# A change to a kernel

A Trainium2 kernel in raw Bass. Each change is traced through the code before it is run; then its result is given, and at the end why.

## The inputs

From the reference program:

~~~python
D_MODEL = 1024
BATCH = 1
SEQ = 256
DEPTH = 2
N_MIXERS = 2
N_ATTN_LAYERS = (DEPTH + 1) // 2
N_SSM_LAYERS = DEPTH // 2
HEAD_DIM = 64
N_HEADS = D_MODEL // (2 * HEAD_DIM)
Q_BLOCK = 128
REL_BUCKETS = 32
REL_MAX_DIST = 128
GROUP_CH = 16
GROUPS = D_MODEL // GROUP_CH
SSM_STATE = 64
SSM_CHUNK = 128
D_FF = 2816
FFN_RESIDUAL = 0.5
PLE_DIM = 256
N_NORMS = 8
RMS_EPS = 1e-6
NEG_INF = -1e30
DEPTH_2 = 1
N_Q_HEADS = 8
N_KV_HEADS = 2
WINDOW = 128
ATT_BLOCK = 128
N_BUCKETS = 32
MAX_DISTANCE = 128
REC_HEADS = 4
REC_KEY_DIM = 128
REC_VAL_DIM = 128
REC_CHUNK = 64
EPS = 1e-6
ATT_Q_W = N_Q_HEADS * HEAD_DIM
ATT_KV_W = N_KV_HEADS * HEAD_DIM
REC_K_W = REC_HEADS * REC_KEY_DIM
REC_V_W = REC_HEADS * REC_VAL_DIM
IN_W = ATT_Q_W + 2 * ATT_KV_W + 2 * REC_K_W + 2 * REC_V_W + 2 * D_MODEL
_drawn_inputs = setup_inputs
def setup_inputs(seed=0):
    out = dict(first_inputs(seed))
    for name, value in second_inputs(seed + 1).items():
        if name != "x":
            out[name + "_2"] = value
    return out
def setup_inputs(seed=0):
    import zlib
    import numpy as np
    out = dict(_drawn_inputs(seed))
    spreads = {}
    factors = {'ssm_lam_re': 64.0,
     'ssm_b_re': 2.856,
     'ssm_b_im': 2.865,
     'ssm_c_re': 2.846,
     'ssm_c_im': 2.875,
     'ssm_b_glu': 8.0,
     'rel_bias_2': 3.139,
     'norm_ffn1_2': 6.564,
     'norm_mix_2': 4.636,
     'attn_sinks_2': 64.0,
     'rec_norm_2': 34.198,
     'norm_ffn2_2': 6.859,
     'norm_ple_2': 64.0,
     'w_ple_gate_2': 2.921}
    for name, (base, spread) in spreads.items():
        noise = np.random.default_rng([zlib.crc32(name.encode()), seed]).standard_normal(out[name].shape)
        drawn = base * np.exp(spread * noise) if base else spread * noise
        out[name] = __import__('jax').numpy.asarray(drawn.astype(out[name].dtype))
    for name, factor in factors.items():
        out[name] = (out[name] * factor).astype(out[name].dtype)
    return out
~~~

## The kernel

This version passes the check below. Parts that the changes do not touch are left out, as marked.

~~~python
import math
from contextlib import ExitStack
import numpy as np
import concourse.bass as bass
from concourse import mybir
D = 1024
S = 256
FF = 2816
NF = FF // 128
U = 2048
HU = U // 2
NRAW = 2
# ... lines 13 to 15 left out
NCH = 64
T = 4
# ... lines 18 to 31 left out
LINEARS = ("ffn0", "v0", "v2", "v3", "wo", "ffn1", "proj0", "gate0", "ffn2", "glu1", "glu2", "ffn3", "proj1", "gate1", "ffn4",
           "w_out", "ffn5", "proj2", "gate2")
BEFORE = ("", "ffn0", "wo", "ffn1", "gate0", "ffn2", "glu2", "ffn3", "gate1", "ffn4", "w_out", "ffn5", "gate2")
BOTH = (0, 1, 0, 1, 0, 1, 0, 1)
ORDER = (0, 0, 1, 0, 1, 1) + BOTH
ORDER_GATED = (0, 0, 1, 1, 0, 1) + BOTH
# ... lines 38 to 43 stand in the diff
    j = f // 2
    return FFN_AT[n] + (8 + 6 * j if j < NF // 2 - 1 else 64) + f % 2
LAST = {f"ffn{n}": down_at(n, NF - 1) for n in range(6)}
LAST.update(v0=ATTN_AT + 3, v2=ATTN_AT + 17, v3=ATTN_AT + 23, wo=ATTN_AT + 31, glu1=GLU_AT + 7, glu2=GLU_AT + 15, w_out=MIX_AT + 53)
LAST.update({f"proj{i}": PLE_AT[i] + 1 for i in range(3)})
# ... lines 49 to 55 left out
def counts(per):
# ... lines 57 to 59 left out
    return lambda k, h, i=None: base[k] + h * per[k] + (per[k] if i is None else i + 1)
N_SQ1 = [0 if k not in POST else 1 if k in GATED else 2 for k in range(N_SET)]
n_sq_first = counts([n + 2 for n in N_SQ1])
def n_sq(k, h, i=None):
# ... lines 64 to 66 left out
    i = n + 1 if i is None else i
# ... lines 68 to 78 left out
    def wait_ge(self, s, n):
        if self.seen.get(id(s), 0) < n:
            self.seen[id(s)] = n
            self.e.wait_ge(s, n)
class Weave:
# ... lines 84 to 87 left out
    def fill(self, n=1):
        while n and self.tasks:
            t = self.tasks.pop(0)
            if next(t, t) is not t:
# ... lines 92 to 103 left out
def program(nc, w, rows, cols, pT, b1c, ssm_s, ssm_b, ssm_c, ssm_cc, oh, idn, eo, x, out, scr):
    f32, f32r, i32 = mybir.dt.float32, mybir.dt.float32r, mybir.dt.int32
    ALU, ACT, AX = mybir.AluOpType, mybir.ActivationFunctionType, mybir.AxisListType
    MUL, ADD, SUB, MAX, BYP = ALU.mult, ALU.add, ALU.subtract, ALU.max, ALU.bypass
    ctx = ExitStack()
    with ctx:
# ... lines 110 to 137 left out
        PS = ctx.enter_context(nc.psum_tensor("PS", [128, 8, 512], f32))
# ... lines 139 to 183 left out
        s_turn, s_rho, s_e1, s_rot, s_dec, s_sc, s_c0, s_k0, s_k5, s_wT, s_xr, m_gg, m_Sv, m_av2, m_sf = (
            sem(n) for n in ("s_turn", "s_rho", "s_e1", "s_rot", "s_dec", "s_sc", "s_c0", "s_k0", "s_k5", "s_wT", "s_xr", "m_gg", "m_Sv", "m_av2", "m_sf"))
        s_vc, s_gc, s_sin, s_zc, s_zk, s_sp, s_kp, s_kb, s_wt, s_wl, s_cst = (
            sem(n) for n in ("s_vc", "s_gc", "s_sin", "s_zc", "s_zk", "s_sp", "s_kp", "s_kb", "s_wt", "s_wl", "s_cst"))
        s_ga, s_gv, s_u, s_uv, s_z0, s_in, s_st, s_ys, s_gelu, s_ghi, s_glo, s_z1, s_z2, s_sig = (
            sem(n) for n in ("s_ga", "s_gv", "s_u", "s_uv", "s_z0", "s_in", "s_st", "s_ys", "s_gelu", "s_ghi", "s_glo",
# ... lines 190 to 241 left out
        kb = cut(32 * T * 32).rearrange("p (i v n) -> p i v n", i=32, v=T)
# ... lines 243 to 260 left out
        uS = xn.rearrange("p h (i n) -> p h i n", i=32)
# ... lines 262 to 269 left out
        zc = stat()
# ... lines 271 to 331 left out
        def sync(sp):
# ... lines 333 to 341 left out
            def row(i):
                sp.dma_start(gr[:, i % 2, :], rows[i:i + 1, :].to_broadcast([128, D])).then_inc(s_row[i % 2], 16)
# ... lines 344 to 379 left out
            sp.dma_start(snkt[:, :], ssm_s[3].to_broadcast([128, 8])).then_inc(l_snk, 16)
            bias_in(0)
            bias_out(0)
            sp.dma_start(lv, ssm_s[2].to_broadcast([128, 256])).then_inc(l_lam, 16)
# ... lines 384 to 421 left out
        def gpsimd(g):
            q = Waits(g)
            ms_n, own = [0], [0]
            def rstd(ms, r, ss, n, scale, eps, done):
                ms_n[0] += 1
                if n == 0:
                    g.tensor_scalar(ms, ss[:, 0:1], ss[:, 1:2], eps, ADD, ADD).then_inc(s_ms, 1)
                elif scale is None:
                    g.tensor_scalar(ms, ss[:, 0:1], eps, None, ADD).then_inc(s_ms, 1)
                else:
                    g.tensor_scalar(ms, ss, scale, eps, MUL, ADD).then_inc(s_ms, 1)
# ... lines 433 to 446 left out
            def link(i, done=s_gc):
                if done is s_gc:
                    own[0] += 1
                return i.then_inc(done, 1)
            def after_own():
                q.wait_ge(s_gc, own[0])
# ... lines 453 to 455 left out
            def tables():
# ... lines 457 to 466 left out
                for v in range(T):
# ... lines 468 to 476 left out
                    for k in range(2):
                        for i in range(2):
                            r = slice(64 * i, 64 * i + 64)
                            g.tensor_copy(cst[r, k, :, v, 16 * i:16 * i + 16], o[k][r]).then_inc(s_cst, 1)
                    xx = o
            def turns():
# ... lines 483 to 487 left out
                while m < NCH:
                    n = min(m, NCH - 1 - m)
                    o, b, t = slice(m + 1, m + 1 + n), slice(1, 1 + n), r_tmp[:, :, 0:n]
                    rm, im_ = (a[:, :, m:m + 1].to_broadcast([128, 32, n]) for a in (re, im))
                    for d, l, r, op in ((re[:, :, o], re[:, :, b], rm, MUL), (t, im[:, :, b], im_, MUL), (re[:, :, o], re[:, :, o], t, SUB),
                                        (im[:, :, o], re[:, :, b], im_, MUL), (t, im[:, :, b], rm, MUL), (im[:, :, o], im[:, :, o], t, ADD)):
                        after_own()
                        link(g.tensor_tensor(d, l, r, op))
                    m *= 2
                after_own()
                link(g.tensor_copy(im[:, :, 0:1], im[:, :, 0:1]), s_rot)
# ... lines 499 to 520 left out
        def scalar(a):
            q = Waits(a)
            bg, ahead = Weave(), Ahead()
            def use(v):
                for u in ahead.upto(v):
# ... lines 526 to 528 left out
                    a.activation(whi[:, u % NSPLIT, :], raw[:, u // 2 % NRAW, u % 2 * HU:u % 2 * HU + HU], ACT.Copy).then_inc(s_hi, 1)
# ... lines 530 to 567 left out
            def evict_hi(k, h):
                if k == STORED:
                    return
                if k == PLACED:
                    b = (4, 6)[h]
# ... lines 573 to 581 stand in the diff
                    p = PS[:, tr_bank(k, h, kq), :].rearrange("p (k t) -> p k t", k=4)
                    a.activation(xhi[:, 4 * kq:4 * kq + 4, 128 * h:128 * h + 128], p, ACT.Copy).then_inc(s_xhi, 1)
            def none(k, h):
                pass
            steps = (none, squares, none, squares2, none, evict_hi, none)
            def settle(k, hooks={}):
                take_turns(k, steps, hooks)
            def ffn(n):
                def up(f):
# ... lines 591 to 603 left out
                    a.activation(hhi[:, f % 4, :], hf[:, f % 2, :], ACT.Copy).then_inc(s_hhi, 1)
# ... lines 605 to 612 left out
            def ple_start(layer):
                q.wait_ge(l_pr, 16 * layer + 16)
                a.activation(phi[:, 0:2, :], pr_t, ACT.Copy).then_inc(s_phi, 1)
            def ple(layer):
                k = (3, 7, 11)[layer]
                v0 = LAST[f"proj{layer}"] - 1
                def projected():
                    for h in range(2):
# ... lines 621 to 624 left out
                        a.activation(prj[:, h, :], flat(4 + 2 * h), ACT.Copy).then_inc(s_prj, 1)
# ... lines 626 to 643 left out
            def turned_weights(h):
# ... lines 645 to 647 left out
                a.activation(turned(aTs[h % 2]), in128(PS[:, o_bank(h), 0:384]), ACT.Copy).then_inc(a_aT, 1)
# ... lines 649 to 655 left out
            def head_hi(h):
                q.wait_ge(a_xt, h + 1)
                a.activation(o_place[h][0], PS[:, o_bank(h), 0:S], ACT.Copy).then_inc(a_oh, 1)
            def query_key(h):
                b = 4 + h % 2
                q.wait_ge(s_used, ATTN_AT + QK_AT[h] + 2)
                a.activation(turned(q_t[:, h, :]), in128(PS[:, b, 0:S]), ACT.Copy, scale=0.125)
                a.activation(k_t[:, h, :], PS[:, b, S:2 * S], ACT.Copy).then_inc(s_qk, 1)
            def values(name, bank, cols, out):
                for h in range(2):
# ... lines 666 to 669 left out
                    a.activation(vv[:, h, out], PS[:, bank + h, cols], ACT.Copy).then_inc(s_vv, 1)
            def attention():
# ... lines 672 to 684 left out
                values("v0", 0, slice(0, 512), slice(0, 512))
                for j in range(4, 30):
                    if j == 18:
                        values("v2", 2, slice(0, 256), slice(512, 768))
                    if j == 24:
                        values("v3", 2, slice(256, 512), slice(768, 1024))
# ... lines 691 to 706 left out
            def inputs_():
# ... lines 708 to 710 left out
                for s in range(T - 1, -1, -1):
# ... lines 712 to 715 left out
                    q.wait_ge(s_wt, T - s)
                    for k in range(2):
                        for i in range(2):
                            r = slice(64 * i, 64 * i + 64)
                            e = a.activation(cst[r, k, :, s, 16 * i:16 * i + 16], o[k][r], ACT.Copy)
                    e.then_inc(s_sp, 1)
                    yield
            def tables():
                for _ in range(6):
                    yield
                for i in range(2):
                    P = slice(16 * i, 16 * i + 16)
# ... lines 728 to 732 left out
                    for tau in range(1, T):
                        for s in range(T - tau):
                            r = 32 * (T - 1 - tau)
                            e = a.activation(kb[32 * s:32 * s + 32, P, s + tau, :], kp[r:r + 32], ACT.Copy)
                        if tau == T - 1:
# ... lines 738 to 740 left out
                    for s in range(T - 1):
                        e = a.activation(kb[32 * s:32 * s + 32, P, s, :], kb[96:128, P, T - 1, :], ACT.Copy)
                    e.then_inc(s_kb, 1)
                    yield
                for i in range(0, 32, 2):
                    q.wait_ge(s_wT, i // 2 + 1)
                    a.activation(wl[:, i:i + 2, :, :], PS[:, 7, :].rearrange("p (i k n) -> p i k n", i=2, k=2), ACT.Copy).then_inc(s_wl, 1)
                    yield
            def s5():
                use(GLU_AT)
                for m in range(2):
                    q.wait_ge(s_sc, 2 * m)
                    q.wait_ge(s_rho, 1)
                    r = rho[:, 16 * m:16 * m + 16][:, :, None]
                    if m == 0:
                        a.activation(decay[:, :, 0:1], r, ACT.Copy, scale=0.0)
# ... lines 757 to 763 stand in the diff
                        d, p = gelu_place(m, vj)
                        a.activation(d, p, ACT.Copy).then_inc(s_ga, 1)
                    q.wait_ge(s_ga, (16, 24)[m])
                    if m:
                        q.wait_ge(s_gv, 8)
                    f = slice(4 * m, 4 * m + 4)
                    d = xhi[:, f, :].rearrange("p c (n v) -> p c n v", v=T)
                    a.activation(d, yg[:, f, :].rearrange("p c (v n) -> p c n v", v=T), ACT.Copy).then_inc(s_ghi, 1)
# ... lines 772 to 778 left out
            def mixers():
# ... lines 780 to 795 left out
                def later():
                    while "B" not in done:
                        yield
                    for h in range(2):
                        yield
                        q.wait_ge(m_kt, h + 1)
                        a.activation(khT[:, h, :], PS[:, 2, :], ACT.Copy).then_inc(m_kT, 1)
                        yield
                    for c in range(7):
                        yield
                        if c == 0:
                            q.wait_ge(m_s, 1)
                            a.activation(stt[:, 0, :], PS[:, 2, :], ACT.Copy).then_inc(m_S, 1)
# ... lines 809 to 813 left out
                    for k in range(2):
                        r = slice(32 * k, 32 * k + 32)
                        e = a.activation(aT[r, :, r], A3[r], ACT.Copy)
                    e.then_inc(m_at, 1)
                    for b in range(2):
                        yield
                        q.wait_ge(m_o, b + 1)
                        for h in range(4):
                            f = slice(128 * h, 128 * h + 128)
# ... lines 823 to 832 left out
                def sliding():
                    for j in range(4):
# ... lines 835 to 852 left out
                        for i in range(2):
                            e = a.activation(turned(w_TT[:, i, :]), in128(PS[:, 6 + i, 0:384]), ACT.Copy)
# ... lines 855 to 858 left out
                        a.activation(hhi[:, j, :], PS[:, 6, 0:S], ACT.Copy).then_inc(a_oh, 1)
# ... lines 860 to 867 left out
                for j in range(2):
                    q.wait_ge(s_used, pair())
                    a.activation(qq[:, 2 * j:2 * j + 2, :], two(4 + n % 2), ACT.Copy)
                    a.activation(gg[:, 2 * j:2 * j + 2, :], two(4 + n % 2), ACT.Copy).then_inc(m_q, 1)
                    n += 1
                bg.add(recurrence())
                for j in range(2):
                    q.wait_ge(s_used, pair())
                    a.activation(turned(flat4(aq[:, 2 * j:2 * j + 2, :])), in128(PS[:, 4 + n % 2, :]), ACT.Copy).then_inc(m_aq, 1)
# ... lines 877 to 879 left out
                a.activation(ak, PS[:, 4 + n % 2, 0:S], ACT.Copy).then_inc(m_ak, 1)
# ... lines 881 to 883 left out
                a.activation(av, PS[:, 4 + n % 2, 0:S].rearrange("p (h n) -> p h n", h=2), ACT.Copy).then_inc(m_av, 1)
# ... lines 885 to 891 left out
                for h in range(2):
                    a.activation(ii[:, h, :], PS[:, h, :], ACT.Copy).then_inc(m_ii, 1)
# ... lines 894 to 912 left out
                a.activation(xhi[:, 0:4, :], gg, ACT.Copy).then_inc(m_rhi, 1)
                for j in range(8):
# ... lines 915 to 917 left out
                    if j < 6:
                        q.wait_ge(m_mg, j + 1)
                        a.activation(m_place[j][0], sgm[j][:, 0, :], ACT.Copy).then_inc(m_phi, 1)
                q.wait_ge(s_used, v0[0])
                for j in (6, 7):
                    q.wait_ge(m_mg, j + 1)
                    a.activation(m_place[j][0], sgm[j][:, 0, :], ACT.Copy).then_inc(m_phi, 1)
# ... lines 925 to 950 left out
        def vector(v):
            q = Waits(v)
            bg, ahead = Weave(), Ahead()
            own = [0]
            def use(u0):
                for u in ahead.upto(u0):
# ... lines 957 to 959 left out
                    v.tensor_tensor(wlo[:, u % NSPLIT, :], src, hi.bitcast(f32), SUB).then_inc(s_lo, 1)
# ... lines 961 to 975 left out
            def link(i, done=s_vc):
                if done is s_vc:
                    own[0] += 1
                return i.then_inc(done, 1)
            def after_own():
                q.wait_ge(s_vc, own[0])
# ... lines 982 to 1011 left out
            def add_x(k, h):
# ... lines 1013 to 1028 left out
                for f in (LO, HI):
                    v.scalar_tensor_tensor(X[:, h, f], src[:, f], by, X[:, h, f], MUL, ADD).then_inc(s_X, 1)
# ... lines 1031 to 1035 left out
                for f in (LO, HI):
                    v.scalar_tensor_tensor(xn[:, h, f], X[:, h, f], r2[k][h], g2[:, f], MUL, MUL).then_inc(s_xn, 1)
            def place_u(k, h):
                if k != PLACED:
                    return
                b = (4, 6)[h]
# ... lines 1042 to 1050 stand in the diff
                for kq in range(2):
                    q.wait_ge(s_xhi, n_ev(k, h, kq))
                    p = PS[:, tr_bank(k, h, kq), :].rearrange("p (k t) -> p k t", k=4)
                    f = (slice(None), slice(4 * kq, 4 * kq + 4), slice(128 * h, 128 * h + 128))
                    v.tensor_tensor(xlo[f], p, xhi[f].bitcast(f32), SUB).then_inc(s_xlo, 1)
            def none(k, h):
                pass
            steps = (gate_or_high, times_g, add_x, none, norm, place_u, evict_lo)
            def ffn(n):
                def up(f):
# ... lines 1061 to 1068 left out
                    v.tensor_tensor(hlo[:, f % 4, :], hf[:, f % 2, :], hhi[:, f % 4, :].bitcast(f32), SUB).then_inc(s_hlo, 1)
# ... lines 1070 to 1077 left out
            def ple_start(layer):
                q.wait_ge(s_phi, layer + 1)
                v.tensor_tensor(plo[:, 0:2, :], pr_t, phi[:, 0:2, :].bitcast(f32), SUB).then_inc(s_plo, 1)
# ... lines 1081 to 1099 left out
            def biased(h):
# ... lines 1101 to 1106 left out
                v.tensor_tensor(sc, PS[:, 6:8, 0:384], big[0][:, 2 * h:2 * h + 2, :], ADD).then_inc(a_add, 1)
# ... lines 1108 to 1110 left out
            def weighted(h):
# ... lines 1112 to 1122 left out
                for c, (l, z) in enumerate(RNG):
                    q.wait_ge(a_rc, 4 * h + 3 + c)
                    e = v.scalar_tensor_tensor(at[:, l:z], pr[:, 0, l:z], s["rc"][:, c:c + 1], pr[:, 1, l:z], MUL, SUB)
                e.then_inc(a_at, 1)
            def head_normed(h):
                s, vc = a_s[h], slice(128 * h, 128 * h + 128)
# ... lines 1129 to 1133 left out
            def head_lo(h):
                hi, lo = o_place[h]
                q.wait_ge(a_oh, h + 1)
                v.tensor_tensor(lo, PS[:, o_bank(h), 0:S], hi.bitcast(f32), SUB).then_inc(a_ol, 1)
            def attention():
# ... lines 1139 to 1150 left out
                for j in range(4, 30):
                    heads(j)
                    half_unit(ATTN_AT + j)
                    if j == 6:
# ... lines 1155 to 1158 left out
                        v.tensor_reduce(lam[:, 0:2], lp.rearrange("p (a b) -> p a b", a=2), AX.X, ADD).then_inc(s_lam, 1)
                    if j == 8:
                        q.wait_ge(s_lexp, 1)
                        v.tensor_tensor(lam[:, 2:3], le[:, 0:1], le[:, 1:2], SUB).then_inc(s_lam, 1)
                        q.wait_ge(s_lam, 4)
                        v.tensor_scalar(lam[:, 3:4], lam[:, 2:3], 0.2, None, ADD).then_inc(s_lam, 1)
# ... lines 1165 to 1173 left out
            def small_exp(dst, src):
# ... lines 1175 to 1186 left out
                for i in range(6, -1, -1):
                    tt(p, p, r, MUL)
                    ts(p, p, c[i], None, ADD, BYP)
                    yield
                ts(kf, kf, 127.0, 8388608.0, ADD, MUL)
                after_own()
                link(v.tensor_copy(ki, kf))
                tt(dst, p, ki.bitcast(f32), MUL)
                yield
            def scalars():
# ... lines 1197 to 1203 left out
                ts(z_t1, z_psi, MAGIC, MAGIC, ADD, SUB)
                tt(z_t1, z_psi, z_t1, SUB, s_turn)
                ts(z_t2, z_psi, 0.25, None, ADD, BYP)
                ts(z_den, z_t2, MAGIC, MAGIC, ADD, SUB)
                tt(z_den, z_t2, z_den, SUB, s_turn)
# ... lines 1209 to 1211 left out
                tt(z_th, z_th, z_psi, ADD)
                after_own()
                link(v.reciprocal(z_th, z_th))
# ... lines 1215 to 1218 left out
                tt(z_t1, z_t1, z_t2, SUB)
# ... lines 1220 to 1224 left out
                tt(rot[:, 0, :, 1], z_psi, z_den, SUB, s_e1)
# ... lines 1226 to 1233 left out
                ts(z_t2, z_ar, 1.0, None, SUB, BYP)
# ... lines 1235 to 1237 left out
                tt(z_qr, z_qr, z_t1, ADD)
# ... lines 1239 to 1242 left out
                tt(z_qi, z_qi, z_t1, SUB)
                tt(z_qi, z_qi, z_th, MUL)
                yield
            def inputs_():
# ... lines 1247 to 1251 left out
                for s in range(T - 1, -1, -1):
                    o = (s_wa, s_wb)[s % 2]
                    zr, zi = (e[:, :, None].to_broadcast([128, 32, 16]) for e in z)
                    if s + 2 < T:
                        q.wait_ge(s_sp, T - s - 2)
                    if s < T - 1:
                        q.wait_ge(s_wt, T - 1 - s)
                    for d, l, r, op, done in ((o[0], xx[0], zr, MUL, s_vc), (s_t1, xx[1], zi, MUL, s_vc), (o[0], o[0], s_t1, SUB, s_vc),
                                              (o[1], xx[0], zi, MUL, s_vc), (s_t1, xx[1], zr, MUL, s_vc), (o[1], s_t1, o[1], ADD, s_wt)):
# ... lines 1261 to 1264 left out
            def tables():
# ... lines 1266 to 1270 left out
                for i in range(2):
                    P = slice(16 * i, 16 * i + 16)
# ... lines 1273 to 1276 left out
                    tt(dd[96:128], idt[96:128, None, 96:128].to_broadcast([32, 16, 32]), dsk[96:128, P, None].to_broadcast([32, 16, 32]), MUL)
                    for _ in range(9):
                        yield
                    q.wait_ge(s_kp, i + 1)
                    q.wait_ge(s_zk, 1)
                    tt(kb[96:128, P, T - 1, :], kp[96:128], dd[96:128], ADD, s_k0)
                    yield
                    for _ in range(4):
                        yield
# ... lines 1286 to 1292 stand in the diff
                    f = slice(4 * m, 4 * m + 4)
                    hi, lo = (a[:, f, :].rearrange("p c (n v) -> p c n v", v=T) for a in (xhi, xlo))
                    y = yg[:, f, :].rearrange("p c (v n) -> p c n v", v=T)
                    v.tensor_tensor(lo, y, hi.bitcast(f32), SUB).then_inc(s_glo, 1)
                for m in range(2):
                    t, b = (a.rearrange("p k i n -> p i k n") for a in (chunk[m], turn_b[m]))
                    f, i16 = slice(1, NCH), slice(16 * m, 16 * m + 16)
# ... lines 1300 to 1313 stand in the diff
                    q.wait_ge(s_dec, m + 1)
                    for k in range(2):
                        flat_ = [a.rearrange("p i n -> p (i n)") for a in (turn_b[m][:, k], decay, chunk[m][:, k])]
                        v.tensor_tensor_scan(*flat_, 0.0, MUL, ADD).then_inc(s_sc, 1)
                    q.wait_ge(s_sc, 2 * m + 2)
                    if m == 0:
                        v.tensor_tensor(t, b, co, MUL).then_inc(s_st, 1)
                        q.wait_ge(s_st, 1)
# ... lines 1322 to 1333 stand in the diff
                for vj in range(8, 16):
                    d, p = gelu_place(1, vj)
                    v.tensor_copy(d, p).then_inc(s_gv, 1)
                low(1)
                linear("glu1", 8)
                g = row_in(ROW_GLU[0])
                for h in range(2):
# ... lines 1341 to 1344 left out
                    v.tensor_tensor(z1[:, h, :], flat(2 * h), g, ADD).then_inc(s_z1, 1)
                linear("glu2", 8, tail=2)
                g = row_in(ROW_GLU[1])
                for h in range(2):
# ... lines 1349 to 1352 left out
                    v.tensor_tensor(xn[:, h, :], flat(4 + 2 * h), g, ADD).then_inc(s_z2, 1)
                take_turns(6, steps)
            def mixers():
# ... lines 1356 to 1360 left out
                def recurrence():
# ... lines 1362 to 1376 left out
                    scan_step(v.tensor_tensor_scan(bq, d0, d1, 0.0, MUL, ADD))
# ... lines 1378 to 1387 left out
                    scan_step(v.tensor_tensor_scan(khf[:, ::-1], d0[:, ::-1], d1[:, ::-1], 0.0, MUL, ADD))
# ... lines 1389 to 1402 left out
                    v.tensor_tensor(half_(khf, 0), half_(khf, 0), f16[:, :, 1:2].to_broadcast([128, 32, 16]), MUL).then_inc(m_kb, 1)
                    yield
                    v.tensor_tensor(half_(bq, 1), half_(bq, 1), f16[:, :, 0:1].to_broadcast([128, 32, 16]), MUL).then_inc(m_kb, 1)
                    done.add("B")
                    yield
                    for s in range(15, -1, -1):
# ... lines 1409 to 1413 left out
                        v.tensor_tensor(c5(pp[i])[:, :, s:16], c5(gg)[:, :, s:16], c5(kq)[:, :, s:s + 1].to_broadcast([128, 64, n]), MUL).then_inc(m_pp, 1)
                        if s:
                            q.wait_ge(m_pp, k + 1)
                            v.tensor_tensor(c5(gg)[:, :, s:16], c5(gg)[:, :, s:16], c5(fq)[:, :, s:s + 1].to_broadcast([128, 64, n]), MUL).then_inc(m_gg, 1)
                        yield
                    done.add("A")
                def later():
# ... lines 1421 to 1424 left out
                    for c in range(7):
                        yield
                        if c:
# ... lines 1428 to 1434 left out
                            for h in range(4):
                                f = slice(128 * h, 128 * h + 128)
                                v.scalar_tensor_tensor(stt[:, c % 2, f], stt[:, (c - 1) % 2, f], fin[:, 8 * h + c:8 * h + c + 1],
                                                       PS[:, 2, f], MUL, ADD).then_inc(m_Sv, 1)
# ... lines 1439 to 1466 left out
                def sliding():
                    for j in range(4):
# ... lines 1469 to 1474 left out
                        v.scalar_tensor_tensor(w_s, PS[:, 6:8, 0:384], 0.125, big[1][:, j::4, :], MUL, ADD).then_inc(a_add, 1)
# ... lines 1476 to 1486 left out
                        v.tensor_tensor(es, sink, mx, SUB).then_inc(w_nm, 1)
                        yield
                        q.wait_ge(a_exp, 8 + j + 1)
                        v.tensor_tensor(dn, sm, es, ADD).then_inc(w_dn, 1)
# ... lines 1491 to 1493 left out
                        for c, (l, z) in enumerate(RNG):
                            v.tensor_tensor(w_pr[:, :, l:z], w_pr[:, :, l:z], dn[:, :, c:c + 1].to_broadcast([128, 2, z - l]), MUL).then_inc(w_p, 1)
# ... lines 1496 to 1500 left out
                        v.tensor_tensor(hlo[:, j, :], PS[:, 6, 0:S], hhi[:, j, :].bitcast(f32), SUB).then_inc(a_ol, 1)
# ... lines 1502 to 1506 left out
                v.tensor_tensor(lb[:, 4:8], p0, lb[:, 0:4], SUB).then_inc(m_lb, 1)
                v.tensor_tensor(lb[:, 8:12], p1, lb[:, 0:4], SUB).then_inc(m_lb, 1)
                q.wait_ge(m_lexp, 1)
                v.tensor_tensor(lb[:, 8:12], lb[:, 8:12], lb[:, 4:8], ADD).then_inc(m_lb, 1)
# ... lines 1511 to 1515 left out
                v.tensor_scalar(lb[:, 12:16], lb[:, 0:4], -1.0, 1.0, MUL, ADD).then_inc(m_lb, 1)
                q.wait_ge(l_eo, 16)
                v.memset(s_eo[:, 63:64], 0.0).then_inc(m_zero, 1)
                for j in range(2):
                    pair()
                    for h in (2 * j, 2 * j + 1):
                        q.wait_ge(m_sf, j + 1)
                        q.wait_ge(m_lb, 7)
                        v.tensor_scalar(fq[:, h, :], fq[:, h, :], lb[:, 12 + h:13 + h], lb[:, h:h + 1], MUL, ADD).then_inc(m_f, 1)
                        q.wait_ge(m_f, 2 * h + 1)
                        v.tensor_scalar(kq[:, h, :], fq[:, h, :], -1.0, 1.0, MUL, ADD).then_inc(m_f, 1)
# ... lines 1527 to 1550 left out
                v.tensor_tensor(xlo[:, 0:4, :], gg, xhi[:, 0:4, :].bitcast(f32), SUB).then_inc(m_rlo, 1)
                for j in range(8):
# ... lines 1553 to 1559 left out
                    v.tensor_tensor(sgm[j][:, 0, :], sgm[j][:, 0, :], sgm[j][:, 1, :], ADD).then_inc(m_mg, 1)
                    if j < 6:
                        q.wait_ge(m_phi, j + 1)
                        v.tensor_tensor(m_place[j][1], sgm[j][:, 0, :], m_place[j][0].bitcast(f32), SUB).then_inc(m_plo, 1)
                for j in (6, 7):
                    q.wait_ge(m_phi, j + 1)
                    v.tensor_tensor(m_place[j][1], sgm[j][:, 0, :], m_place[j][0].bitcast(f32), SUB).then_inc(m_plo, 1)
# ... lines 1567 to 1596 left out
        def tensor(pe):
            q = Waits(pe)
            bg = Weave()
            def mm(o, l, r, start, stop):
                return pe.matmul(o, l, r, start=start, stop=stop)
            def mm_add(o, l, r):
                return pe.matmul(o, l, r, start=False, stop=True, skip_group_check=True)
# ... lines 1604 to 1753 left out
            def bias_tiles(k):
# ... lines 1755 to 1758 left out
                mm(PS[0:b_nh[k], 7, 0:384], b_tab[0:32, 0:b_nh[k]], b_oh[0:32, :], True, True).then_inc(s_bt, 1)
# ... lines 1760 to 1778 left out
            def times_v(h):
                bo, aTi, vc = o_bank(h), aTs[h % 2], slice(128 * h, 128 * h + 128)
                q.wait_ge(a_aT, h + 1)
                q.wait_ge(s_vv, (2, 2, 4, 6)[h // 2])
                mm(PS[:, bo, 128:256], aTi[:, 0:128], vv[:, 0, vc], True, False)
                mm(PS[:, bo, 128:256], aTi[:, 128:256], vv[:, 1, vc], False, True)
                mm(PS[:, bo, 0:128], aTi[:, 256:384], vv[:, 0, vc], True, True).then_inc(a_av, 1)
# ... lines 1786 to 1790 left out
            def attention():
                def values(name, cols, bank, ns, last, by_half=None):
                    w_n = cols.stop - cols.start
                    per = HU // w_n
                    for h in range(2):
                        for low, n in [(b, n) for b in (False, True) for n in ns] if by_half is not None and not h else [(None, n) for n in ns]:
                            if low is not True and by_half is not None:
                                q.wait_ge(s_xhi, n_ev(by_half, h, n // 2))
                            if low is not False and by_half is not None:
                                q.wait_ge(s_xlo, n_ev(by_half, h, n // 2))
                            if low is False and h == 0 and n == 2:
# ... lines 1802 to 1804 left out
                            for k in range(per):
                                kt = per * n + k
                                l_hi, l_lo = (a[:, 128 * h:128 * h + 128] for a in x_acts[kt])
                                for i, (l, r) in enumerate(((l_hi, hi), (l_hi, lo), (l_lo, hi))):
                                    if low is None or low == (i == 2):
                                        e = mm(PS[:, bank + h, cols], l, r[:, k, :], kt + i == 0, kt == 7 and i == 2)
                            if low is False:
# ... lines 1812 to 1825 left out
                values("v0", slice(0, 512), 0, range(4), True, 1)
                for h in range(8):
                    if h == 6:
                        for n in range(2):
                            values("v2", slice(0, 256), 2, (n,), n == 1)
# ... lines 1831 to 1837 left out
                for n in range(2):
                    values("v3", slice(256, 512), 2, (n,), n == 1)
                    heads(22 + n)
                q.wait_ge(s_qk, 8)
                linear("wo", o_place, 4, tail=2, step=-2, ready=lambda k: q.wait_ge(a_ol, k + 1),
                       between=lambda: q.wait_ge(s_vv, 6), after=lambda k: heads(24 + k))
            def tables():
# ... lines 1845 to 1848 left out
                for i in range(2):
# ... lines 1850 to 1852 left out
                    for n in range(16):
                        for k in range(2):
                            l = cst[:, k, 16 * i + n, :, :].rearrange("p s n -> p (s n)")
                            e = mm(PS[:, 7, 32 * n:32 * n + 32], l, c0[k][:, 16 * i + n, :], k == 0, k == 1)
# ... lines 1857 to 1864 left out
                for i in range(0, 32, 2):
                    if i:
                        q.wait_ge(s_wl, i // 2)
                    for n in range(4):
                        l = cst[:, n % 2, i + n // 2, :, :].rearrange("p s n -> p (s n)")
                        e = pe.transpose(PS[:, 7, 128 * n:128 * n + 128], l, idt[:, :])
# ... lines 1871 to 1909 stand in the diff
                linear("glu1", x_acts, 0, ready=lambda k: q.wait_ge(s_glo, k // 4 + 1))
                q.wait_ge(s_gelu, 2)
                linear("glu2", x_acts, 4, tail=2)
                settle(6)
            def mixers():
# ... lines 1915 to 1934 left out
                def recurrence():
# ... lines 1936 to 1940 left out
                    for h in range(4):
                        for c in range(8):
                            k, g = c % 4, 2 * h + c // 4
                            e = mm_add(A3[32 * k:32 * k + 16, g, 16:32], kh[:, h, 32 * c:32 * c + 16], bq[:, S * h + 32 * c + 16:S * h + 32 * c + 32])
# ... lines 1945 to 1949 left out
                    for s in range(15, -1, -1):
                        i = s % 2
                        q.wait_ge(m_pp, 16 - s)
                        for k in range(4):
                            for u in range(2):
                                r = pp[i].rearrange("p h (g c u t) -> p (h g) c u t", g=2, c=4, u=2)[:, :, k, u, s:16]
                                row = 16 * u + s
                                e = mm_add(A3[32 * k:32 * k + 32, :, row:16 * u + 16], s_eo[:, 31 - row:63 - row], r)
# ... lines 1958 to 1960 left out
                def later():
# ... lines 1962 to 1974 left out
                    for b in range(2):
                        mm(PS[:, b, :], zero.to_broadcast([128, 128]), khT[:, 0, :], True, True)
                    for c in range(7):
                        r = slice(32 * (c % 4), 32 * (c % 4) + 32)
# ... lines 1979 to 1982 left out
                        for h in range(4):
                            f = slice(128 * h, 128 * h + 128)
                            e = mm(PS[:, 2, f], khT[r, c // 4, f], ii[r, c // 4, f], True, True)
# ... lines 1986 to 1994 left out
                        for h in range(4):
                            f = slice(128 * h, 128 * h + 128)
                            e = mm_add(PS[32 * k:32 * k + 32, n // 4, f], b5[:, h, n, :], stt[:, c % 2, f])
# ... lines 1998 to 2000 left out
                    for b in range(2):
                        q.wait_ge(m_at, 1)
                        q.wait_ge(m_av2, 1)
                        for h in range(4):
                            f = slice(128 * h, 128 * h + 128)
# ... lines 2006 to 2125 left out
                linear("w_out", m_place, 0, tail=2, ready=lambda k: q.wait_ge(m_plo, k + 1))
# ... lines 2127 to 2156 left out
def pack(i):
# ... lines 2158 to 2208 left out
    pairs = [np.concatenate([cut(wa, j), cut(i["w_rec_proj_2"][0], j)], 0) for j in range(8)]
# ... lines 2210 to 2222 left out
def layout(i):
# ... lines 2224 to 2246 left out
    def own(a):
# ... lines 2248 to 2277 left out
~~~

## The check

Each version is built for the chip and then run in the instruction-level simulator with its race detector on. The run must end, and the outputs must be finite and agree with the reference within bounds. A version can fail by a data race, a semaphore race, a deadlock, NaN or inf, wrong values, a read of memory that it has not written, or a refusal by the build. The simulator fills memory that was never written with NaN and refuses most reads of bytes that still belong to an earlier tile.

## Change 1, to the kernel above

~~~diff
--- before.py
+++ after.py
@@ -38,6 +38,7 @@
 ORDER_LAST = (0, 0, 0, 1, 1, 1) + BOTH
 ORDER_DEFER = (0, 0, 0, 0, 1, 1, 0, 1, 0, 1, 0, 1)
 LO, HI = slice(0, 512), slice(512, D)
+N_PLACE = (12, 6)
 def up_at(n, f):
     return FFN_AT[n] + (2 * f if f < 2 else 4 + 6 * (f // 2 - 1) + 2 * (f % 2))
 def down_at(n, f):
@@ -573,9 +574,9 @@
                     q.wait_ge(s_tr, n_tr(k, h))
                     p = PS[:, b:b + 2, :].rearrange("p b (c n s) -> p (b c) n s", c=4, s=T)
                     u = uS[:, h, :, :].rearrange("p (c j) n -> p c j n", j=4)
-                    for j in range((3, 2)[h]):
-                        for s in range(T):
-                            a.activation(u[32 * s:32 * s + 32, :, j, :], p[32 * j:32 * j + 32, :, :, s], ACT.Copy).then_inc(s_u, 1)
+                    for js in range(N_PLACE[h]):
+                        j, s = js // T, js % T
+                        a.activation(u[32 * s:32 * s + 32, :, j, :], p[32 * j:32 * j + 32, :, :, s], ACT.Copy).then_inc(s_u, 1)
                     return
                 for kq in range(2):
                     q.wait_ge(s_tr, n_tr(k, h, kq))
@@ -757,7 +758,7 @@
                     a.activation(decay[:, :, 1:NCH], r.to_broadcast([128, 16, NCH - 1]), ACT.Copy).then_inc(s_dec, 1)
                 for m in range(2):
                     q.wait_ge(s_ys, m + 1)
-                    q.wait_ge(s_in, 4)
+                    q.wait_ge(s_in, 8)
                     a.activation(gelu[m], flat(4 * m), ACT.Gelu_apprx_tanh).then_inc(s_gelu, 1)
                     q.wait_ge(s_gelu, m + 1)
                     for vj in range((16, 8)[m]):
@@ -1042,9 +1043,9 @@
                 q.wait_ge(s_tr, n_tr(k, h))
                 p = PS[:, b:b + 2, :].rearrange("p b (c n s) -> p (b c) n s", c=4, s=T)
                 u = uS[:, h, :, :].rearrange("p (c j) n -> p c j n", j=4)
-                for j in range((3, 2)[h], 4):
-                    for s in range(T):
-                        v.tensor_copy(u[32 * s:32 * s + 32, :, j, :], p[32 * j:32 * j + 32, :, :, s]).then_inc(s_uv, 1)
+                for js in range(N_PLACE[h], 4 * T):
+                    j, s = js // T, js % T
+                    v.tensor_copy(u[32 * s:32 * s + 32, :, j, :], p[32 * j:32 * j + 32, :, :, s]).then_inc(s_uv, 1)
             def evict_lo(k, h):
                 if k in (PLACED, STORED):
                     return
@@ -1286,7 +1287,6 @@
                 for i in range(0, 32, 2):
                     yield
             def s5():
-                v.memset(zc, 0.0).then_inc(s_z0, 1)
                 q.wait_ge(s_rot, 1)
                 def low(m):
                     q.wait_ge(s_ghi, m + 1)
@@ -1300,14 +1300,15 @@
                     xi = PS[:, 4 * m:4 * m + 4, :].rearrange("p b (i k n) -> p (b i) k n", i=4, k=2)[:, :, :, 0:NCH - 1]
                     co, si = (rot[:, c, i16, :][:, :, None, :].to_broadcast([128, 16, 2, NCH]) for c in range(2))
                     link(v.memset(t[:, :, :, 0:1], 0.0))
-                    for i8 in (slice(0, 8), slice(8, 16)):
-                        q.wait_ge(s_in, 2 * m + 1 + i8.start // 8)
-                        link(v.tensor_tensor(t[:, i8, :, f], xi[:, i8], co[:, i8, :, f], MUL))
+                    n = (4, 8)[m]
+                    for z in range(0, 16, n):
+                        q.wait_ge(s_in, 4 * m + (z + n) // 4)
+                        link(v.tensor_tensor(t[:, z:z + n, :, f], xi[:, z:z + n], co[:, z:z + n, :, f], MUL))
                         if m:
-                            q.wait_ge(s_in, 4)
-                        link(v.tensor_tensor(b[:, i8, :, f], xi[:, i8], si[:, i8, :, f], MUL), s_xr)
+                            q.wait_ge(s_in, 8)
+                        link(v.tensor_tensor(b[:, z:z + n, :, f], xi[:, z:z + n], si[:, z:z + n, :, f], MUL), s_xr)
                     after_own()
-                    q.wait_ge(s_xr, 2 * m + 2)
+                    q.wait_ge(s_xr, (4, 6)[m])
                     link(v.tensor_tensor(t[:, :, 0, f], t[:, :, 0, f], b[:, :, 1, f], ADD))
                     link(v.tensor_tensor(t[:, :, 1, f], t[:, :, 1, f], b[:, :, 0, f], SUB))
                     after_own()
@@ -1322,12 +1323,13 @@
                         v.tensor_tensor(b[:, :, 0, :], b[:, :, 0, :], si[:, :, 0, :], MUL).then_inc(s_st, 1)
                         v.scalar_tensor_tensor(b[:, :, 1, :], b[:, :, 1, :], -1.0, si[:, :, 1, :], MUL, MUL).then_inc(s_st, 1)
                         continue
-                    link(v.tensor_tensor(t, b, co, MUL))
-                    after_own()
-                    link(v.tensor_tensor(b, b, si, MUL))
-                    after_own()
-                    v.tensor_tensor(t[:, :, 0, :], t[:, :, 0, :], b[:, :, 1, :], SUB).then_inc(s_st, 1)
-                    v.tensor_tensor(t[:, :, 1, :], t[:, :, 1, :], b[:, :, 0, :], ADD).then_inc(s_st, 1)
+                    for z in (slice(0, 8), slice(8, 16)):
+                        link(v.tensor_tensor(t[:, z], b[:, z], co[:, z], MUL))
+                        after_own()
+                        link(v.tensor_tensor(b[:, z], b[:, z], si[:, z], MUL))
+                        after_own()
+                        v.tensor_tensor(t[:, z, 0, :], t[:, z, 0, :], b[:, z, 1, :], SUB).then_inc(s_st, 1)
+                        v.tensor_tensor(t[:, z, 1, :], t[:, z, 1, :], b[:, z, 0, :], ADD).then_inc(s_st, 1)
                 use(GLU_AT)
                 low(0)
                 q.wait_ge(s_gelu, 2)
@@ -1871,39 +1873,41 @@
                     e.then_inc(s_wT, 1)
                     yield
             def s5():
-                for n in (3, 7, 10, 14, 17):
+                for n in (3, 6, 9, 12, 15):
                     q.wait_ge(s_u, n)
                     fill_in(0, GLU_AT, 3)
-                q.wait_ge(s_u, 20)
-                q.wait_ge(s_uv, 12)
+                q.wait_ge(s_u, sum(N_PLACE))
+                q.wait_ge(s_uv, 8 * T - sum(N_PLACE))
                 q.wait_ge(s_cst, 16)
                 for m in range(2):
                     for i in range(16 * m, 16 * m + 16):
                         for k in range(2):
                             o = PS[:, i // 4, 128 * (i % 4) + 64 * k:128 * (i % 4) + 64 * k + 64]
                             e = mm(o, wl[:, i, k, :], uS[:, :, i, :], True, True)
-                        if i % 8 == 7:
+                        if i % 4 == 3:
                             e.then_inc(s_in, 1)
-                        if i % 4 == 3 and i < 28 and i != 15:
+                        if i in (11, 19, 27):
                             fill_in(7, GLU_AT, 1)
                 def yb(i):
                     return PS[:, 4 * (i // 16) + i % 16 // 8, 64 * (i % 8):64 * (i % 8) + 64]
-                q.wait_ge(s_z0, 1)
                 q.wait_ge(s_kb, 2)
                 for m in range(2):
-                    q.wait_ge(s_xr, 2 * m + 2)
+                    q.wait_ge(s_xr, (4, 6)[m])
                     for i in range(16 * m, 16 * m + 16):
+                        own = kb[:, i, :, :].rearrange("p v n -> p (v n)")
                         if i % 8 == 0:
-                            mm(PS[:, 4 * m + i % 16 // 8, :], zc.to_broadcast([128, 128]), kb[:, 0:4, :, :], True, True)
-                        mm_add(yb(i), kb[:, i, :, :].rearrange("p v n -> p (v n)"), uS[:, :, i, :])
+                            mm(yb(i), own, uS[:, :, i, :], True, True)
+                        else:
+                            mm_add(yb(i), own, uS[:, :, i, :])
                     whole, turned_ = chunk[m], turn_b[m]
+                    i16, lower, upper = range(16), range(8), range(8, 16)
                     if m == 0:
-                        terms = ((1, 0, whole[:, 0]), (1, 1, whole[:, 1]), (2, 1, turned_[:, 0]), (3, 0, turned_[:, 1]))
+                        terms = ((1, 0, whole[:, 0], i16), (1, 1, whole[:, 1], i16), (2, 1, turned_[:, 0], i16), (3, 0, turned_[:, 1], i16))
                     else:
-                        terms = ((4, 0, whole[:, 0]), (5, 1, whole[:, 1]))
-                    for ready, k, state in terms:
+                        terms = ((4, 0, whole[:, 0], lower), (5, 1, whole[:, 1], lower), (6, 0, whole[:, 0], upper), (7, 1, whole[:, 1], upper))
+                    for ready, k, state, pairs in terms:
                         q.wait_ge(s_st, ready)
-                        for i in range(16):
+                        for i in pairs:
                             e = mm_add(yb(16 * m + i), cst[:, k, 16 * m + i, :, :].rearrange("p v n -> p (v n)"), state[:, i, :])
                     e.then_inc(s_ys, 1)
                 q.wait_ge(s_gelu, 1)
~~~

### Trace

1. The hunks in order:
- `N_PLACE = (12, 6)` is a new module constant.
- Scalar `evict_hi` and vector `place_u` are re-split by `js`. They touch banks 4..7, `uS`, `s_u` and `s_uv`.
- The scalar gelu wait goes from `s_in` 4 to 8.
- The vector memset of `zc` with its `s_z0` increment is removed.
- The vector rotation of `xi` runs in pieces of 4 (m=0) or 8 (m=1), with new `s_in` and `s_xr` values.
- The vector back-rotation for m=1 is split in two halves, so `s_st` reaches 7.
- Tensor `s5` has new `s_u`/`s_uv` thresholds, `s_in` every 4 matrices and fewer fills. The zero matmul gives way to a starting matmul, and the m=1 terms split into lower and upper.

2. Placement counts, T=4. Scalar h=0 takes js 0..11, so j=0..2 with all s, as before. Scalar h=1 takes js 0..5: (0,0)..(0,3), (1,0), (1,1). Total 18. Vector h=0 takes 12..15, which is j=3, and h=1 takes 6..15: (1,2), (1,3), then j=2,3. Total 4+10=14. The tensor engine waits for `sum(N_PLACE)` = 18 and `8 * T - sum(N_PLACE)` = 32-18 = 14. The early waits 3,6,9,12,15 all lie at or below 18. All 32 blocks of `uS` are written once each, and the counts are exact.

3. Do the two engines meet in a PSUM bank? For h=1 both read banks 6 and 7 after the same `s_tr` value. Before, scalar read quadrants 0,1 and vector 2,3. Now scalar js 4,5 and vector js 6,7 all read partitions 32..63. No semaphore orders these reads. The Trainium skill's PSUM page says two engines reading one bank and quadrant at once raise a collision on the chip.
The issue order separates them in the usual schedule. Vector does its two quadrant-1 copies first, while scalar first does four on quadrant 0. Each copy is 256 elements. By the skill's cycle tables, vector needs about 2×(120+256)/0.96 ≈ 0.8 µs and scalar reaches js=4 after about 4×(172+256)/1.2 ≈ 1.4 µs. The overlap needs vector to arrive more than about half a microsecond late. Bytes are only read, and the outputs land in disjoint pieces of `uS`. This stays an open risk: there is no ordering line, and it is a read against a read.

4. Input products: the matrix i goes to bank `i // 4`, and `i % 4 == 3` gives increments at i=3,7,...,31, eight in all. Vector m=0, n=4: z=0 waits (0+4)/4=1, z=4 waits 2, z=8 waits 3, z=12 waits 4. `xi` merges (bank, i) with 4 per bank, so z=0 reads bank 0 only, complete at value 1. While vector reads bank 0, tensor writes bank 1 or later. m=1, n=8: z=0 waits 4+2=6 (banks 4,5), z=8 waits 8 (banks 6,7). Every value is reachable.

5. Do earlier writes into `turn_b[0]` or `chunk[0]` hit bytes still read? The first `t` product now starts after i=3 instead of i=7. The memset of column 0 across all of `t` already came ahead of any `s_in` wait, but it shows only that those columns of `chunk[0]` are free. The placement of `turn_b[0]` is in left-out lines, so its aliasing cannot be settled. For m=1 the wait before `b` was 4, meaning all 32 matrices; it is now 8, still all 32. The scalar `gelu` wait is translated the same way. Neither is loosened.

6. `s_xr`: m=0 gives four increments, m=1 two more, total 6. Both vector and tensor wait `(4, 6)[m]`. With the full count the last read of banks 4m..4m+3 through `xi` is past; vector is strict FIFO, and the preceding `t` product reads the same bank before its `b` product. Tensor then overwrites banks 4m and 4m+1 only. `after_own()` still covers the `t` products before the ADD and SUB.

7. Does dropping the zero matmul leave stale sums? The removed operation covered the full bank with start. Now i=0 does `mm(yb(i), own, uS[:, :, i, :], True, True)` on columns 0..63 with a 128-column stationary, so all four quadrants. The skill's PSUM page states that `first_mm` clears bits of the entire 2 KiB bank in the written quadrants, data untouched. Then i=1 at columns 64..127 has clear bits and overwrites the old input product; i=7 ends at column 511. i=8 does the same for bank 1; i=16 and 24 for banks 4 and 5. Later terms find the bits set and add. No second start falls in a bank while its sums are open, so the stale products vanish. Operand shapes equal those of the old `mm_add`, and `skip_group_check=True` covers the columns with no start of their own.

8. Removed wait `s_z0`: it protected only `zc`, whose printed reader is the deleted matmul. The mixers use a different name, `zero`. `s_kb` and `s_xr` waits remain before the first output product. Further readers of `zc` in left-out lines cannot be checked.

9. `s_st`: m=0 yields 1 (`b*co`), 2, 3. In m=1 the lower half gives 4 (SUB, component 0) and 5 (ADD, component 1), the upper half 6 and 7. Tensor terms wait 4,5 for `range(8)` and 6,7 for `range(8, 16)`. State `whole[:, 0]` at i=0..7 is final at 4. While tensor reads it, vector writes in `t` and `b` only component 1 of indices 0..7 (the ADD) and indices 8..15. Within a half, `b*co` reads `b` before `b*si` overwrites it, with `after_own()` between, then another before SUB. The scan's completion is awaited by `s_sc` 2m+2. Values equal the old ones.

10. Fills now occur at i=11,19,27 in bank 7, whose input products come at i=28..31 with start set, so any fill data there is overwritten. The body of `fill_in` is left out, but this hunk only removes calls from positions already used. The name `own` in tensor `s5` is local and leaves the vector's list alone; `n` and `z` in vector `s5` replace `i8` and clash with no printed use.

11. Weighing: counts, bank clearing and half-split states all close. The riskiest new access is the unsynchronised pair of quadrant-1 reads in banks 6,7, followed by the unseen placement of `turn_b[0]`. For the first, `for js in range(N_PLACE[h], 4 * T)` puts vector's two shared-quadrant reads at its front and scalar's at its end, and no bytes are written there. A pass is forecast, with a bank conflict as the main alternative.

Verdict before the run: it passes the check (chance of passing: 70 in 100).

### Result

The version failed with a data race.

~~~text
PsumBankConflict: PSUM bank conflict (core 0): Activation READ(PS) and the earlier DVE READ(PS) both use PSUM bank 6, partitions 32-63, and nothing orders them: the earlier instruction is DVE instruction #679 and engine Activation is only synchronized with DVE instructions through #673.
Prior Instruction I-4870 : DVE TensorCopy out=[dt.float32@xn_set+197664:[[2048, 32], [128, 8], [1, 32]]] in=[dt.float32@PS_set+134147:[[4096, 32], [4, 256]]]  update:S[s_uv]++1
Current Instruction I-2221 : ACT Activation out=[dt.float32@xn_set+1056:[[2048, 32], [128, 8], [1, 32]]] in=[dt.float32@PS_set+134144:[[4096, 32], [4, 256]], 0, 1, 0] func=ActivationFunctionType.Copy  update:S[s_u]++1
~~~

## Trying a fix

Step 3 found it: `N_PLACE = (12, 6)` splits quadrant 1 for h=1. The message pairs Activation's js=4 read (I-2221) with DVE's js=7 read (I-4870), bank 6, partitions 32-63. A repair can add an order: waiting for vector's js 6 and 7 before scalar's js=4 keeps the 18/14 split.

~~~diff
--- before.py
+++ after.py
@@ -576,4 +576,6 @@
                     u = uS[:, h, :, :].rearrange("p (c j) n -> p c j n", j=4)
                     for js in range(N_PLACE[h]):
+                        if h == 1 and js == T:
+                            q.wait_ge(s_uv, 6 * T - sum(N_PLACE))
                         j, s = js // T, js % T
                         a.activation(u[32 * s:32 * s + 32, :, j, :], p[32 * j:32 * j + 32, :, :, s], ACT.Copy).then_inc(s_u, 1)
~~~

The wait is for 24-18 = 6: four `s_uv` increments from h=0, then js 6 and 7. Vector's later copies use quadrants 2 and 3, so only disjoint quadrants remain concurrent. Printed `place_u` waits on `s_tr` alone, so a deadlock would need a left-out hook that makes vector wait for scalar's last placements. Later increments come in vector's order. A hidden fault in the rotation or bank start is the larger risk. Chance of passing: 82 in 100.

The patched version failed with a data race.

~~~text
RaceCondition: Single-core race (core 0)
WRITE(SC) without proper synchronization with prior op READ(SC) which is PE instruction #5129, but this WRITE is only synchronized with PE instructions through #5128.
Prior Instruction I-12039 :  PE Matmult out=[dt.float32@PS_set+512:[[4096, 128], [1, 64]]] in=[dt.float32@xn_set+128:[[2048, 128], [1024, 2], [1, 32]], dt.float32@SC_set+1024:[[21248, 128], [1, 128]]] start_tensor_calc=True stop_tensor_calc=True tile_size=(128, 128) tile_position=(0, 0) 
Current Instruction I-4884 : DVE TensorTensor out=[dt.float32@SC_set+1:[[21248, 128], [64, 4], [1024, 2], [1, 63]]] in=[dt.float32@PS_set:[[4096, 128], [64, 8], [1, 63]], dt.float32@rot_set+2049:[[4096, 128], [64, 4], [0, 2], [1, 63]]] op=AluOpType.mult  update:S[s_xr]++1
~~~

### A second try, on top of the first

The bank conflict no longer shows; the run now stops at a second fault that it hid. The WRITE is DVE's (I-4884): `b` for m=0, z=0, `SC` from element 1, four i in steps of 64, k 1024 apart. The READ is PE's weights (I-12039), 128 elements at `SC` 1024, output at bank 1, column 0: `wl[:, 4, 0, :]`, so `wl` likely starts at `SC` 0 with 256 elements per i. Component 1 of `b` covers 1024..1279, which is i=4, but `s_in` 1 now ends at i=3; it used to end at i=7. All of `turn_b[0]`, 2048 elements, covers i=0..7. A repair must have `b` wait for `s_in` 2. The `t` product may keep its early start: the column-0 memset of `chunk[0]` precedes any `s_in` wait. m=1 already waits for 8.

~~~diff
--- before.py
+++ after.py
@@ -1307,6 +1307,5 @@
                         q.wait_ge(s_in, 4 * m + (z + n) // 4)
                         link(v.tensor_tensor(t[:, z:z + n, :, f], xi[:, z:z + n], co[:, z:z + n, :, f], MUL))
-                        if m:
-                            q.wait_ge(s_in, 8)
+                        q.wait_ge(s_in, (2, 8)[m])
                         link(v.tensor_tensor(b[:, z:z + n, :, f], xi[:, z:z + n], si[:, z:z + n, :, f], MUL), s_xr)
                     after_own()
~~~

Value 2 comes after i=7, so every `wl` read under `turn_b[0]` is over before its first write; later pieces wait for 2, 3 and 4 anyway. The tensor engine reaches i=7 without waiting for `s_xr`, so the new wait closes no cycle. The m=1 wait is unchanged. What remains is a third hidden fault: the split m=1 back-rotation and the starting matmuls have not been shown to pass, though their counts close. Chance of passing: 84 in 100.

The patched version passed the check.

The run confirms both waits together: `s_uv` 6 orders the shared quadrant, and `s_in` 2 puts every `b` product after i=7. The patch cures both faults and keeps the 18/14 split. It gives up the overlap of scalar's last two copies with vector's first two, and of the first `b` product with i=4..7. That `wl` starts at `SC` 0 was inferred from offsets. The memset of `chunk[0]` writes column 0 alone, so by itself it does not show that the first `t` product may start after i=3; the passing run supports that start. The patched version was not run on a chip.

## Why change 1 failed

Two rules decide the case. The first comes from the Trainium skill's PSUM page: two engines must be kept apart by bank × quadrant, reads against reads included. Before the change, `for j in range((3, 2)[h])` and its vector counterpart gave each engine whole quadrants. By that page a chip raises `PSUM_COLLISION` (status 1004) and mostly returns wrong data when the reads overlap in time; whether they overlap here was not run.

The second is write after read: a buffer that shares bytes with weights may be written only after the last matmul that reads those bytes. Before the change, the first increment of `s_in` came at `i % 8 == 7`, so a wait for 1 already covered i=0..7, all that lies under `turn_b[0]`. With `i % 4 == 3`, one increment no longer covers it. The new value for z=0 followed the PSUM bank of `xi` and left the weights out.

The trace in hindsight. Step 3 found the exact pair and stated that "No semaphore orders these reads", then let it go on an estimate: "about 2×(120+256)/0.96 ≈ 0.8 µs" against "4×(172+256)/1.2 ≈ 1.4 µs". It timed both engines from one common pass of `s_tr` and discounted a late vector engine. Timing is no order, and vector's copies stand behind its own earlier steps, so it may arrive late. Calling it "a read against a read" also set aside the page's rule that such reads collide.

Step 11 repeated the error by treating the front and end positions in `for js in range(N_PLACE[h], 4 * T)` as protection. It named this pair as the riskiest access and still forecast a pass; a certain lack of order on one bank and quadrant should have decided the verdict.

Step 5 asked the right question about `turn_b[0]` and saw the start move from i=7 to i=3, but left the aliasing unsettled. An early wait cut from eight matrices to four was a loosening whatever the placement, and the old wait deserved to be treated as possible protection of more than the bank. Step 4 checked the new `s_in` values for m=0 only against the bank read through `xi`, not against the bytes that `b` writes.

The counts in step 2 (18 and 14), the `s_xr` and `s_st` values and the bank clearing in step 7 stand in the patched version.

To carry over. When PSUM copies are redistributed between ScalarE and VectorE, list each engine's bank and 32-partition quadrant; a shared one needs a semaphore between the accesses even if both only read, and estimated durations do not replace it. When a semaphore comes to count smaller steps, recheck each wait against the bytes that the waiting instruction writes as well as those it reads.
